# A change to a kernel

A Trainium2 kernel in raw Bass. Each change is traced through the code before it is run; then its result is given, and at the end why.

## The inputs

From the reference program:

~~~python
D_MODEL = 1024
BATCH = 1
SEQ = 512
DEPTH = 2
GRID_W = 64
CTX_LEN = 256
N_MIXERS = 2
N_GLA_LAYERS = (DEPTH + 1) // 2
N_MLA_LAYERS = DEPTH // 2
EPS = 1e-6
GLA_HEADS = 4
GLA_DK = D_MODEL // 2 // GLA_HEADS
GLA_DV = D_MODEL // GLA_HEADS
GLA_GATE_RANK = 16
GLA_GATE_NORMALIZER = 16.0
GLA_CHUNK = 64
GLA_IN = 2 * GLA_HEADS * GLA_DK + 2 * GLA_HEADS * GLA_DV
MLA_HEADS = 8
MLA_NOPE = 128
MLA_ROPE = 64
MLA_QK = MLA_NOPE + MLA_ROPE
MLA_V = 128
MLA_Q_RANK = 384
MLA_KV_RANK = 256
MLA_DOWN = MLA_Q_RANK + MLA_KV_RANK + MLA_ROPE
ROPE_THETA = 10000.0
ROPE_FREQS = MLA_ROPE // 4
Q_BLOCK = 128
D_FF = 2816
CONV_W = 3
HEAD_DIM = 64
SWA_Q_HEADS = 8
SWA_KV_HEADS = 2
WINDOW = 128
BLOCK = 128
DIFF_HEADS = 4
DIFF_QK_DIM = 64
DIFF_V_DIM = 2 * DIFF_QK_DIM
D_FF_2 = ((8 * D_MODEL // 3 + 127) // 128) * 128
CONV_WIDTH = 3
NEG = -1e30
SWA_Q = SWA_Q_HEADS * HEAD_DIM
SWA_KV = SWA_KV_HEADS * HEAD_DIM
DIFF_Q = DIFF_HEADS * 2 * DIFF_QK_DIM
DIFF_V = DIFF_HEADS * DIFF_V_DIM
def setup_inputs(seed=0):
    out = dict(first_inputs(seed))
    for name, value in second_inputs(seed + 1).items():
        if name != "x":
            out[name + "_2"] = value
    return out
def setup_inputs(seed=0):
    import zlib
    import numpy as np
    out = dict(_drawn_inputs(seed))
    spreads = {}
    factors = {'gla_gate_b': 4.126,
     'gla_out_norm': 4.358,
     'mla_q_lora_norm': 8.0,
     'mla_kv_lora_norm': 3.168,
     'mla_q_norm': 8.0,
     'mla_k_norm': 8.0,
     'ffn_conv_b': 3.029,
     'qn_a_2': 8.0,
     'kn_a_2': 8.0,
     'sink_2': 8.0,
     'qn_b_2': 5.516,
     'kn_b_2': 5.922,
     'lk2_2': 4.175,
     'subln_2': 3.916,
     'g_ffn_2': 3.25,
     'conv_b_2': 4.673}
    for name, (base, spread) in spreads.items():
        noise = np.random.default_rng([zlib.crc32(name.encode()), seed]).standard_normal(out[name].shape)
        drawn = base * np.exp(spread * noise) if base else spread * noise
        out[name] = __import__('jax').numpy.asarray(drawn.astype(out[name].dtype))
    for name, factor in factors.items():
        out[name] = (out[name] * factor).astype(out[name].dtype)
    return out
~~~

## The kernel

This version passes the check below. Parts that the changes do not touch are left out, as marked.

~~~python
# ... lines 1 to 3 stand in the diff
from concourse import mybir
F32 = mybir.dt.float32
F32R = mybir.dt.float32r
I32 = mybir.dt.int32
ALU = mybir.AluOpType
ACT = mybir.ActivationFunctionType
AX = mybir.AxisListType
P = 128
D = 1024
DT = D // P
NX, NC_ = 512, 256
NT = NX + NC_
SEG_X, SEG_C = (0, NX), (NX, NT)
ALL, ONLY_X = (SEG_X, SEG_C), (SEG_X,)
EPS = 1e-6
FF = 2816
FT = FF // P
FH = FT // 2
CHUNK = 64
GH = 4
NCH = NT // CHUNK
NTT = NT // P
# ... lines 26 to 32 stand in the diff
MLA_T, SECOND_T = 99, (195, 289)
LN_EXP_SET = 6
SILU_SET = 18
LAMBDA_INIT = [0.8 - 0.6 * float(np.exp(-0.3 * l)) for l in range(2)]
C_ID, C_ONE, C_BLK, C_LAM, C_FIX = 0, 128, 256, 384, 392
PC_COS, PC_SIN, PC_MASK = 128, 640, 1152
PC_SCAN, PC_FWD, PC_BWD = 0, 768, 896
PC = 1536
def constants():
    fix = np.zeros((P, C_FIX), np.float32)
    fix[:, C_ID:C_ID + P] = np.eye(P)
    fix[:, C_ONE:C_ONE + P] = 1.0
    for b in range(2):
        fix[64 * b:64 * b + 64, C_BLK + 64 * b:C_BLK + 64 * b + 64] = 1.0
    for l in range(2):
        fix[:, C_LAM + l] = -LAMBDA_INIT[l]
        fix[:, C_LAM + 2 + l] = 1.0 - LAMBDA_INIT[l]
    fix[:, C_LAM + 5] = EPS
    i = np.arange(P)
    gla = np.zeros((P, PC), np.float32)
    gla[:, PC_SCAN:PC_SCAN + NT] = (np.arange(NT) % CHUNK != 0)
    gla[:, PC_FWD:PC_FWD + P] = i[:, None] <= i[None, :]
    gla[:, PC_BWD:PC_BWD + P] = i[:, None] >= i[None, :]
    def rotary(angle):
        t = np.zeros((P, PC), np.float32)
        two = np.concatenate([angle, angle]).astype(np.float64)
        sign = np.where(i % 2 == 0, -1.0, 1.0)[:, None]
        t[:, PC_COS:PC_COS + NX] = np.cos(two)
        t[:, PC_SIN:PC_SIN + NX] = sign * np.sin(two)
        return t
    tok = np.arange(NX)
    f = np.arange(64)
    inv = (np.float32(10000.0) ** (-np.arange(16, dtype=np.float32) / np.float32(16))).astype(np.float32)
    where = np.where((f // 32)[:, None] == 0, (tok // 64)[None, :], (tok % 64)[None, :]).astype(np.float32)
# ... lines 67 to 72 left out
def wait(eng, point):
    if point is not None:
# ... lines 75 to 77 left out
        self.sems, self.n, self.passed = sems, {k: 0 for k in sems}, []
    def at(self, name, lag=0, on=None):
# ... lines 80 to 84 left out
    def out(self, name, by=1):
        self.n[name] += by
        self.passed = [*self.passed[-1:], self.at(name)]
        return self.sems[name], by
# ... lines 89 to 182 left out
        "xt": np.ascontiguousarray(x.T.reshape(DT, P, NT).transpose(1, 0, 2).reshape(P, DT * NT)),
        "vectors": np.ascontiguousarray(np.concatenate([f(g) for _, _, f in VECTORS], axis=0).T),
        "ada_first": np.ascontiguousarray(ada[0:ADA_FIRST].reshape(4, 4, P, 1024).transpose(0, 2, 1, 3).reshape(4, P, 4096)),
        "ada": np.ascontiguousarray(g["w_ada"].reshape(2, 1024, 48, P).transpose(0, 2, 3, 1).reshape(ADA_STEPS, P, 1024)[[vector_rows(b) for b in range(ADA_STEPS - ADA_FIRST)]]),
        "c_rows": np.ascontiguousarray(np.broadcast_to(np.concatenate([g["c"].reshape(-1), g["c_ctx"].reshape(-1)]), (P, 2048))),
        "gate_w2": both_gates(g["gla_gate_w2"][0], g["gla_gate_b"][0]),
        "weights": np.concatenate([in_tile_order(f(g)) for _, _, f in weight_tiles()]),
        "const": constants(),
    }
def mla_specs(QN0, QR0, MK0, MV0):
    s = [dict(kind="norm", latent="q", k=3, dmas=2, segs=ONLY_X, half=True, dim=64, gain="qn_rope",
              dst=QR0 + j * NX, rope=QR0 + j * NX) for j in range(4)]
    s += [dict(kind="norm", latent="q", k=3, dmas=1, segs=ONLY_X, half=False, dim=P, gain="qn_nope",
               dst=QN0 + h * NX) for h in range(8)]
    s += [dict(kind="norm", latent="kv", k=2, dmas=1, segs=ALL, half=False, dim=P, gain="kn_nope",
               dst=MK0 + h * NT) for h in range(8)]
    s += [dict(kind="turn", latent="kv", k=2, dmas=1, segs=ALL, dst=MV0 + h * P, pitch=D) for h in range(8)]
    return s
def second_specs(QA0, KA0, VA0, QB0, KB0, VB0):
    def normed(dst, gain, dmas=1):
        return dict(kind="norm", k=8, dmas=dmas, segs=ONLY_X, half=True, dim=64, gain=gain, dst=dst, rope=dst)
    def turned(dst, pitch):
        return dict(kind="turn", k=8, dmas=1, segs=ONLY_X, dst=dst, pitch=pitch)
    s = [normed(QA0 + j * NX, "qn_a", 2) for j in range(4)]
    s += [normed(KA0, "kn_a"), turned(VA0, P)]
    s += [normed(QB0 + m * NX, "qn_b") for m in range(4)]
    s += [normed(KB0 + m * NX, "kn_b") for m in range(4)]
    s += [turned(VB0 + m * P, NX) for m in range(4)]
    return s
def build(nc, A, out):
    ctx = ExitStack()
    with ctx:
        def sb(name, shape, dt=F32):
# ... lines 216 to 226 stand in the diff
        CF = sb("fixed_constants", [P, C_FIX])
        CP = sb("phase_constants", [P, PC])
        MOD = sb("modulation", [P, 2 * 48 * 2])
        GAIN = sb("norm_gains", [P, 64])
        CS = sb("silu_c", [P, 2 * DT + 30])
        ADA_IN = sb("modulation_weights", [P, 1024])
        ST = sb("row_stats", [P, 64])
        DEC = sb("chunk_decay", [P, 2, 7 * NCH])
        LAM = sb("lambdas", [P, 8])
        G1S = sb("ones_gate", [P, DT])
        VT = sb("vectors", [P, N_VEC])
        col, n_cols = {}, 0
        for name, n, _ in VECTORS:
            col[name] = n_cols
            n_cols += n
        def v_(name, i=0, n=1):
            return VT[:, col[name] + i:col[name] + i + n]
        SINK = v_("sinks", 0, 16)
        ROWS = [k for k, _, _ in weight_tiles()]
        N_TILES = len(ROWS)
# ... lines 247 to 252 stand in the diff
        def seg_n(s):
            return s[1] - s[0]
        def pair(q):
            return PSF[:, q * 1024 + 128:q * 1024 + 128 + NT]
        def flat(q):
            return PSF[:, q * 1024:q * 1024 + NT]
        def pieces(segs):
            return ((0, HALF), (HALF, HALF)) if segs is ALL else ((0, NX),)
        def width(segs):
            return NT if segs is ALL else NX
        def lin_at(t, segs, slots, upper=0):
            if segs is ALL:
                return pair((t + upper) % slots)
            if slots == 4:
# ... lines 267 to 277 stand in the diff
            return AR[:, start:start + size]
        def hi_of(nt):
            return lambda k, a=0, n=None: r_(k * nt + a, n or nt)
        def lo_of(nt):
            return lambda k, a=0, n=None: r_(8 * nt + k * nt + a, n or nt)
        ADA0 = 12288
        def ada_weights(s):
            return f_(ADA0 + s * 1024, 1024)
        MIX_BLOCKS, FFN_BLOCKS, FFN_LEAD = 32, 48, 4
        C_ROWS = (24576, 29184)
        def ada_block(b):
            if b < MIX_BLOCKS:
                return f_(C_ROWS[0] + 2048 + b % 4 * 1024, 1024)
            return ADA_IN[:, :] if b % 2 else f_(C_ROWS[1] + 2048, 1024)
        V0, W0, QK0, R0, W2_0, Z1_0 = 18432, 0, 12288, 24576, 30720, 31744
        ACT0 = 12288
        CN0, LC0, QN0, QR0, MK0, MV0, KPE0, PT0 = 3072, 12288, 12288, 10240, 16384, 22528, 28672, 29440
        CNQ0 = PT0
        RAW0 = 24576
        def halves(ap):
            return ap.rearrange("p (a b) -> p a b", a=2)
# ... lines 299 to 305 stand in the diff
            state_done upd o_done o_taken sq_made on_made ot_done gated u_made silu_made prod_made act_hi act_ready
            tail_sum tail_rs tail_made rot_in0 rot_in1 kpe_in rope_made lat_sq lat_sum kpe_squared cn_done kpe_made
            nm_made e_made p_made tp_done pt_made pv_done y_hi y_done od_made
            lam_in lam_sum lam_exp sub_rs zero_made raw_hi raw_done raw_scaled dve_gate""".split()
        sems = {n: ctx.enter_context(nc.semaphore(n)) for n in names}
        def conv_col(kind, l, tap, part, half, i):
            if kind == 1:
                return v_("conv_w", l * 132 + tap * 44 + part * FT + half * FH + i)
            return v_("conv_w2", l * 66 + tap * FT + half * FH + i)
        def bias_col(kind, l, part, half, i):
            if kind == 1:
                return v_("conv_b", l * 44 + part * FT + half * FH + i)
            return v_("conv_b2", l * 22 + half * FH + i)
        GLA_ORDER = [[4, 5, 0, 1, 2, 3], [5, 4, 3, 2, 1, 0]]
        def gla_tile(h, j):
            return AF[:, W0 + (h % 2 * 8 + j) * NT:W0 + (h % 2 * 8 + j + 1) * NT]
        def gate_sums(h, d):
            return gla_tile(h, 4 + d) if h else T[:, 4 + d, :]
        def key_gates(h, d):
            return gla_tile(h, 2 + d) if h else T[:, 2 + d, :]
        def keys(h, d):
            return key_gates(h, d)
        def queries(h, d):
            return gla_tile(h, d) if h else gate_sums(h, d)
        def decay(h, kind):
            return DEC[:, h % 2, kind * 2 * NCH:(kind + 1) * 2 * NCH].rearrange("p (d c) -> p d c", d=2)
        def tile_decay(h):
            return DEC[:, h % 2, 6 * NCH:7 * NCH].rearrange("p (d t) -> p d t", d=2)
        def r_tile(h, v):
            return R0 + (2 * h + v) * NT
        def y_tile(h, v):
            return QK0 + (h + 4 * v) * NT
        def work(d):
            return PSF[:, 2560 + d * NT:2560 + (d + 1) * NT]
        def normed_piece(t):
            return T[:, 4 + t // 3, t % 3 * 256:t % 3 * 256 + 256]
        def mixed(h):
            return AF[:, W0 + (h % 2 * 8 + 6) * NT:W0 + (h % 2 * 8 + 8) * NT].rearrange("p (a n) -> p a n", a=2)[:, :, NT // 2:NT]
        GATED = [T[:, 2, :], ADA_IN[:, 0:NT]]
        STATE = [T[:, 3, 0:512], SQSUM[:, 0:512]]
        LATENTS = ((3, NX, LC0, 384, CNQ0), (2, NT, LC0 + 3 * NX, 256, CN0), (1, NT, LC0 + 3 * NX + 2 * NT, 64, None))
        E1 = [T[:, 2 + n, :] for n in range(4)]
        KV_ROOT, KPE_ROOT, KPE_SQ = (f_(a, NT) for a in (6144, 9216, 8448))
        KV_BUFS = [X[:, 3 * t:3 * t + 3, NX:NT] for t in range(2)]
# ... lines 350 to 356 stand in the diff
        PT1 = [AF[:, PT0 + i * NT:PT0 + (i + 1) * NT] for i in range(4)]
        PTB = AF[:, PT2:PT2 + 2048].rearrange("p (t q) -> p t q", q=NX)
        BAND = 9
        def band_step(n):
            return 2 * (n - BAND) if BAND <= n < 18 else None
        def window(q):
            return max(0, q - 1), min(3, q + 1) - max(0, q - 1) + 1
        block = ctx.enter_context(nc.Block())
        const, weights = A["const"], A["weights"]
        NFIX = [C_FIX + i * PC for i in range(4)]
        @block.sync
# ... lines 368 to 377 stand in the diff
            for n in range(4):
                sp.dma_start(f_(ADA0 + n * 4096, 4096), A["ada_first"][n]).then_inc(*C.out(f"ada_in{n}", 16))
            def load_block(b):
                held = 4 if b < MIX_BLOCKS else 2
                if b >= held and not MIX_BLOCKS <= b < MIX_BLOCKS + held:
                    sp.wait_ge(sems["mod_made"], 2 + b - held + 1)
                sp.dma_start(ada_block(b), A["ada"][b]).then_inc(*C.out(f"block_in{b % held}" if b < MIX_BLOCKS else f"late_in{b % 2}", 16))
            def swap_rows(to, dst, landed):
                for row in range(2):
                    sp.dma_start(to[row:P:2, :], AF[1 - row:P:2, dst:dst + NX]).then_inc(*C.out(landed, 16))
            def swap(dst, made, turned):
                sp.wait_ge(sems["tail_made"], made)
                r = turned % 2
                if turned >= 2:
# ... lines 392 to 405 stand in the diff
            for t in range(3):
                load(t)
            sp.dma_start(CP[:, :], const[:, NFIX[0]:NFIX[0] + PC]).then_inc(*C.out("pc_dma", 16))
            sp.dma_start(AF[:, W2_0:W2_0 + 512], A["gate_w2"]).then_inc(*C.out("w2_dma", 16))
            sp.wait_ge(sems["ada_done"], ADA_FIRST)
            sp.dma_start(f_(C_ROWS[0], 2048), A["c_rows"]).then_inc(*C.out("rows_in", 16))
            for b in range(4):
                load_block(b)
            for t in range(3, N_TILES):
                load(t)
                for b in (2 * t - 2, 2 * t - 1):
                    if b < MIX_BLOCKS:
                        load_block(b)
                if t == FFN_T[0] + 3:
                    sp.dma_start(f_(C_ROWS[1], 2048), A["c_rows"]).then_inc(*C.out("rows_in", 16))
                if 0 <= t - FFN_T[0] - FFN_LEAD < FFN_BLOCKS:
                    load_block(MIX_BLOCKS + t - FFN_T[0] - FFN_LEAD)
                if t == GLA_OUT + 4:
                    sp.wait_ge(*C.next("o_done", GH))
                    sp.dma_start(CP[:, :], const[:, NFIX[1]:NFIX[1] + PC]).then_inc(*C.out("pc_dma", 16))
                swap_for(t)
                if t == FFN_T[1]:
                    sp.wait_ge(sems["rope_made"], MLA_ROPES)
                    sp.dma_start(CP[:, :], const[:, NFIX[2]:NFIX[2] + PC]).then_inc(*C.out("pc_dma", 16))
            C.n["free_v"] = 4 * 68 + 2 * 8 - 8
            for m in range(DT):
                sp.wait_ge(*C.next("free_v"))
                sp.dma_start(out[:, m * NX:(m + 1) * NX], X[:, m, 0:NX]).then_inc(*C.out("out_dma", 16))
            sp.wait_ge(*C.at("out_dma"))
        @block.tensor
        def _(pe):
            C = Counts(sems)
            ident, ones, blk = CF[:, C_ID:C_ID + P], CF[:, C_ONE:C_ONE + P], CF[:, C_BLK:C_BLK + P]
            mm = pe.matmul
            def linear(n, segs, hi, lo, free, slots, ready=None, between=None, upper=0):
                tiles = range(C.n["lin_done"], C.n["lin_done"] + n)
                for t in tiles:
                    pe.wait_ge(sems["w_lo"], t + 1)
                    wait(pe, C.at(free, lag=slots - 1))
                    C.n[free] += 1
                n_k = ROWS[tiles[0]]
                for k in range(n_k):
                    if ready is not None:
                        pe.wait_ge(*ready(k))
                    c = slice(k * P, (k + 1) * P)
                    for t in tiles:
                        for a, (w, x) in enumerate(((w_hi(t), hi), (w_hi(t), lo), (w_lo(t), hi))):
# ... lines 453 to 455 left out
                        if k == n_k - 1:
                            last.then_inc(*C.out("lin_done"))
                    if between is not None:
# ... lines 459 to 463 left out
            def norm_sum(segs):
                dst = pair(C.n["lin_done"] % 4) if segs is ALL else PS[:, 4, :]
# ... lines 466 to 472 left out
            pe.wait_ge(*C.next("setup_dma", 32))
# ... lines 474 to 512 left out
            for m in range(1, 24):
# ... lines 514 to 516 left out
                if m == 18:
                    pe.wait_ge(*C.at("vt_done"))
                    pe.wait_ge(*C.next("w2_dma", 16))
# ... lines 520 to 535 left out
            def gla_scores(h):
# ... lines 537 to 541 left out
                for n, group in enumerate((((0, t) for t in range(4)), ((1, t) for t in range(4)), ((d, t) for t in (4, 5) for d in range(2)))):
# ... lines 543 to 554 left out
            for h in range(GH):
# ... lines 556 to 562 left out
                def carried(j):
                    for d in range(2):
                        t = GLA_ORDER[d][j]
                        pe.wait_ge(sems["upd"], first + 2 * (j - 1) + d + 1)
                        last = mm(PS[:, t // 2, t % 2 * 256:t % 2 * 256 + 256], queries(h, d)[:, t * P:(t + 1) * P],
                                  STATE[d][:, (j - 1) % 2 * 256:(j - 1) % 2 * 256 + 256], start=False,
                                  stop=(GLA_ORDER[1 - d].index(t) <= j), skip_group_check=True)
# ... lines 570 to 607 left out
            def ffn(segs, raw=False):
                nt = width(segs)
                hi, lo = (raw_hi, raw_lo) if raw else (hi_of(nt), lo_of(nt))
                a_hi = lambda k, a, n: r_(ACT0 + k * nt + a, n)
                a_lo = lambda k, a, n: r_(ACT0 + FH * nt + k * nt + a, n)
                if raw:
# ... lines 614 to 617 left out
                for half in range(2):
                    for m in range((1 if raw else 2) * (half == 0), 2 * FH):
# ... lines 620 to 622 left out
            class Tail:
                def __init__(self):
                    self.n = 0
                def stage2(self, spec, behind):
# ... lines 627 to 631 left out
                    if spec["kind"] == "norm":
                        if spec["segs"] is ALL:
# ... lines 634 to 640 left out
            def pipeline(specs, lin):
                tail = Tail()
                for n in range(len(specs) + 1):
                    if n < len(specs):
                        lin(n, specs[n])
                    if n >= 1:
                        tail.stage2(specs[n - 1], int(n < len(specs)))
            norm_sum(ALL)
            linear(2, ONLY_X, hi, lo, "free_a", 2, progress("h_done", 8))
            def latent_sum(m):
# ... lines 651 to 657 left out
                src = KPE_SQ if m == 2 else SQSUM
                for s, n in pieces(segs):
                    last = mm(dst[:, s:s + n], blk if m == 2 else ones, src[:, s:s + n], start=True, stop=True)
# ... lines 661 to 666 left out
            specs = mla_specs(QN0, QR0, MK0, MV0)
# ... lines 668 to 681 left out
            pipeline(specs, lin)
            pe.wait_ge(*C.at("tail_sum", on="tail_made"))
            pe.wait_ge(sems["rope_made"], MLA_ROPES)
# ... lines 685 to 737 left out
            specs = second_specs(QA0, KA0, VA0, QB0, KB0, VB0)
# ... lines 739 to 741 left out
            for l in range(2):
# ... lines 743 to 746 left out
                first, t0 = C.n["free_a"], C.n["lin_done"]
                tails, turns, normed = C.n["tail_sum"], MLA_ROPES + ROPES * l, MLA_NORMS + 13 * l
                base, fed = C.n["nm_made"], C.n["y_done"]
                def taken_from(n):
                    if specs[n]["kind"] == "norm":
                        pe.wait_ge(sems["tail_rs"], normed + sum(s["kind"] == "norm" for s in specs[:n + 1]))
                    else:
                        pe.wait_ge(sems["tail_made"], tails + n + 1)
                def tail(n):
# ... lines 756 to 758 left out
                    if specs[n]["kind"] == "norm":
# ... lines 760 to 806 left out
                def between(n):
                    p = band_step(n)
                    def at(k):
                        if n == 0 and k == 3:
                            sums()
                        if p is not None:
# ... lines 813 to 819 left out
                        if n and k == (3 if p is None else 5):
                            tail(n - 1)
                        if p is not None:
# ... lines 823 to 832 left out
                pe.wait_ge(sems["rope_made"], turns + ROPES)
# ... lines 834 to 877 left out
                        scores(n + 2)
                    if n % 4 == 1:
                        if n > 4:
                            square_sum(n // 4 - 1)
                        return
                    if n % 4 == 2:
                        values(n - 2)
                    if n:
                        values(n - 1)
                scores(0)
                scores(1)
                tail(17)
                ready = progress("y_done", 4)
                for m in range(8):
                    linear(1, ONLY_X, hi2, lo2, "free_v", 2, ready if m == 0 else None,
                           lambda k: difference(m, k), t0)
                values(15)
                square_sum(3)
                for name in ("nm_made", "e_made", "p_made", "pt_made"):
                    C.n[name] += 16
                residual(ONLY_X, lambda k, a, n: hi2(k + 4, a, n), lambda k, a, n: lo2(k + 4, a, n), progress("y_done", 4), 2, 4)
                ffn(ONLY_X, True)
        @block.scalar
        def _(act):
            C = Counts(sems)
            eps = CF[:, C_LAM + 5:C_LAM + 6]
            def step(out_, in_, func, signal, after=None, **kw):
                wait(act, after or C.before_last())
                act.activation(out_, in_, func, **kw).then_inc(*C.out(signal))
            def load_set(which):
                act.add_instruction(mybir.InstLoadActFuncSet(name=nc.get_next_instruction_name(), act_func_set_id=which))
            def inverse_root(dst, src, dim, signal):
                step(dst, src, ACT.Ln, "act_own", scale=1.0 / dim, bias=eps)
                step(dst, dst, ACT.Exp, signal, after=C.at("act_own"), scale=-0.5)
# ... lines 912 to 918 stand in the diff
                C.n["lin_done"] += 1
                split_to(t + 2)
                return t
            def norm(segs, shift, dim=D):
                t, nt = C.n["lin_done"], width(segs)
                load_set(LN_EXP_SET)
                act.wait_ge(*C.next("sum_done"))
                inverse_root(T[:, 2, 0:nt], pair(t % 4) if segs is ALL else PS[:, 4, :], dim, "rs_made")
                for k in range(DT):
                    act.wait_ge(*C.next("t_made"))
                    for s in segs:
                        step(r_(k * nt + s[0], seg_n(s)), T[:, (0, 1, 3)[k % 3], s[0]:s[1]], ACT.Identity,
                             "h_hi" if s is segs[-1] else "act_own", bias=shift(k, s))
                    if k == 2:
                        split_to(t + 2)
            def factor():
                load_set(LN_EXP_SET)
                act.wait_ge(*C.next("sum_done"))
                inverse_root(RS, halves(PS[:, 4, :]), D, "rs_made")
            def residual(segs, squares, gain=None):
                nt, added = width(segs), C.n["sq_added"]
                for m in range(8):
                    ahead()
                    C.n["free_v"] += 1
                    if squares:
                        square(m, X[:, m, 0:nt], nt, added, C.at("free_v"))
                    if gain is not None:
                        step(r_(RAW0 + m * NX, NX), X[:, m, 0:NX], ACT.Identity, "raw_hi", scale=gain(m), bias=v_("zero"))
                if squares:
                    C.n["sq_added"] += 6
            def square(m, x, nt, added, ready):
                wait(act, ready)
                if m >= 3:
                    act.wait_ge(sems["sq_added"], added + m - 2)
                step(T[:, 4 + m % 2, 0:nt] if m else SQSUM[:, 0:nt], x, ACT.Square, "res_sq")
            def ffn_up(kind, l, half, segs):
                nt = width(segs)
                for i in range(FH):
                    raw = kind == 2
                    for part in range(2):
# ... lines 959 to 961 left out
                        if kind == 1 or part == 0:
                            if raw:
                                act.wait_ge(*C.next("raw_scaled"))
                            else:
                                act.wait_ge(*C.at("lin_done"))
                            step(T[:, part, 0:nt], SCALED[i % 2] if raw else lin_at(t, segs, 4), ACT.Identity, "u_made",
# ... lines 968 to 970 left out
                    if kind == 1 or raw:
# ... lines 972 to 985 left out
            act.wait_ge(*C.next("setup_dma", 32))
            act.wait_ge(*C.next("zero_made"))
            for s, nm in enumerate(("c", "cc")):
                step(CS[:, s:2 * DT:2], v_(nm, 0, 8), ACT.Silu, "cs_made")
            act.wait_ge(*C.next("x_dma", 16))
# ... lines 991 to 993 left out
            def mod_shift(l, kind):
                base = l * 96 + (0 if kind == 0 else 24) * 2
                return lambda k, s: MOD[:, base + 2 * k + (0 if s is SEG_X else 1):base + 2 * k + (0 if s is SEG_X else 1) + 1]
# ... lines 997 to 1013 left out
            def chunk_ends(h):
                for d, at in enumerate((63, 0)):
# ... lines 1016 to 1024 left out
            def silu_rows(n):
                act.wait_ge(*C.next("rows_in", 16))
                step(f_(C_ROWS[n], 2048), f_(C_ROWS[n], 2048), ACT.Silu, "rows_silu")
            silu_rows(0)
            for m in range(25):
                t = ahead()
                act.wait_ge(*C.at("lin_done"))
                src = lin_at(t, ALL, 2)
                if m == 17:
                    act.wait_ge(sems["mod_made"], 2 + MIX_BLOCKS)
                if m == 0:
                    step(f_(Z1_0, NT), src, ACT.Identity, "free_a", bias=v_("gate_one"))
                elif m <= 8:
                    step(f_(QK0 + (m - 1) * NT, NT), src, ACT.Copy, "free_a")
                elif m <= 16:
                    if m >= 11:
                        act.wait_ge(*C.next("tr_done"))
                    step(T[:, (m - 1) % 2, :], src, ACT.Copy, "free_a")
                else:
                    step(f_(R0 + (m - 17) * NT, NT), src, ACT.Silu, "free_a")
# ... lines 1045 to 1093 left out
            def pipeline(specs, slots, latents):
                for n in range(len(specs) + 1):
                    latents(n)
                    if n < len(specs):
                        par, sp_ = n % 2, specs[n]
                        t = ahead()
                        act.wait_ge(*C.at("lin_done"))
                        wait(act, C.at("tail_sum", on="tail_made"))
                        src, nt = lin_at(t, sp_["segs"], slots), width(sp_["segs"])
                        if sp_["kind"] == "norm":
                            step(T[:, par, 0:nt], src, ACT.Square, "act_own")
                            step(T[:, 2 + par, 0:nt], src, ACT.Copy, "free_a")
                        else:
                            step(T[:, par, 0:nt], src, ACT.Copy, "free_a")
                    if n >= 1:
                        par, sp_ = (n - 1) % 2, specs[n - 1]
                        C.n["tail_sum"] += 1
                        if sp_["kind"] == "norm":
                            act.wait_ge(*C.at("tail_sum"))
                            nt = width(sp_["segs"])
                            src = pair(2 + par) if sp_["segs"] is ALL else PS[:, 4 + 2 * par, :]
                            inverse_root(T[:, 4 + par, 0:nt], src, sp_["dim"], "tail_rs")
# ... lines 1116 to 1139 left out
            for m in range(6):
                t = ahead()
                act.wait_ge(*C.at("lin_done"))
# ... lines 1143 to 1176 left out
            specs = second_specs(QA0, KA0, VA0, QB0, KB0, VB0)
            SC = 0.125
            for l in range(2):
# ... lines 1180 to 1184 left out
                def squared(n):
# ... lines 1186 to 1188 left out
                    step(T[:, n % 2, 0:NX], T[:, 2 + n % 2, 0:NX], ACT.Square if specs[n]["kind"] == "norm" else ACT.Copy, "free_a")
                def tail_root(n):
                    if specs[n]["kind"] != "norm":
# ... lines 1192 to 1215 left out
                for n in range(1, 18):
                    squared(n - 1)
                    p = band_step(n)
                    if p is not None and p >= 6 and p % 4 == 2:
                        outputs((p - 6) // 4)
                    if p is None:
                        tail_root(n - 1)
                    ahead()
                    if p is not None:
# ... lines 1225 to 1227 left out
                    if p is not None:
# ... lines 1229 to 1276 left out
        def _(dve):
# ... lines 1278 to 1282 left out
            def split_to(last):
                while C.n["w_lo"] <= min(last, N_TILES - 1):
                    t = C.n["w_lo"]
                    dve.wait_ge(sems["w_hi"], t + 1)
                    step(tt, "w_lo", w_lo(t), raw(t), w_hi(t).bitcast(F32), ALU.subtract)
            def ahead():
                t = C.n["lin_done"]
                C.n["lin_done"] += 1
                split_to(t + 2)
                return t
            def norm(segs, gain, shift):
                t, nt = C.n["lin_done"], width(segs)
                wait(dve, C.at("dve_own"))
                dve.wait_ge(*C.next("rs_made"))
                def scaled(k):
                    for s in segs:
                        step(stt, "t_made" if s is segs[-1] else "dve_own", T[:, (0, 1, 3)[k % 3], s[0]:s[1]], X[:, k, s[0]:s[1]],
                             gain(k, s), T[:, 2, s[0]:s[1]], ALU.mult, ALU.mult)
                scaled(0)
                for k in range(DT):
# ... lines 1303 to 1305 left out
                    for s in segs:
                        step(stt, "h_done" if s is segs[-1] else "dve_own", r_(8 * nt + k * nt + s[0], seg_n(s)),
# ... lines 1308 to 1320 left out
            def modulation(b):
                rows, late = vector_rows(b), b >= MIX_BLOCKS
                dve.wait_ge(sems["rows_silu"], 1 + late)
# ... lines 1324 to 1333 left out
            def residual(segs, gate, squares, upper=0, gain=None):
                nt = width(segs)
                for m in range(8):
                    late_modulation(C.n["lin_done"])
                    t = ahead()
                    dve.wait_ge(*C.at("lin_done"))
                    for s in segs:
                        x = X[:, m, s[0]:s[1]]
                        step(stt, "free_v" if s is segs[-1] else "dve_own", x, lin_at(t, segs, 4, upper)[:, s[0]:s[1]], gate(m, s), x,
# ... lines 1343 to 1345 left out
                    if gain is not None and m:
# ... lines 1347 to 1349 left out
                if gain is not None:
                    raw_low(7, gain)
            def conv(kind, l, half, i, part, segs, src):
                marks = []
                for s in segs:
                    n = seg_n(s)
                    u, b = T[:, part, s[0]:s[1]], src[:, s[0]:s[1]]
                    step(stt, "dve_own", u[:, 1:n], b[:, 0:n - 1], conv_col(kind, l, 0, part, half, i), u[:, 1:n], ALU.mult, ALU.add)
                    marks.append(C.at("dve_own"))
                for s, mark in zip(segs, marks):
                    n = seg_n(s)
                    u, b = T[:, part, s[0]:s[1]], src[:, s[0]:s[1]]
                    step(stt, "free_v" if s is segs[-1] else "dve_own", u[:, 0:n - 1], b[:, 1:n],
                         conv_col(kind, l, 2, part, half, i), u[:, 0:n - 1], ALU.mult, ALU.add, after=mark)
            def ffn_up(kind, l, half, segs):
                nt = width(segs)
                for i in range(FH):
                    raw = kind == 2
                    for part in range(2):
                        late_modulation(C.n["lin_done"])
                        t = ahead()
                        src = lin_at(t, segs, 4)
                        if raw and part == 0:
                            dve.wait_ge(*C.at("lin_done"))
                            src = SCALED[i % 2]
                            step(tt, "raw_scaled", halves(src), halves(lin_at(t, segs, 4)), RS, ALU.mult)
                        if kind == 1 or part == 0:
                            dve.wait_ge(*C.next("u_made"))
                            conv(kind, l, half, i, part, segs, src)
                        else:
                            dve.wait_ge(*C.at("lin_done"))
# ... lines 1381 to 1385 left out
                    if raw:
# ... lines 1387 to 1401 left out
            dve.wait_ge(*C.next("setup_dma", 32))
# ... lines 1403 to 1424 left out
            def mod_gain(l, kd):
                def g(k, s):
                    a = ((l * 2 + kd) * 2 + (0 if s is SEG_X else 1)) * 8 + k
                    return GAIN[:, a:a + 1]
                return g
            def mod_col(l, tile):
                def g(m, s):
                    a = 2 * m + (l * 96 + 2 * tile + (0 if s is SEG_X else 1))
# ... lines 1433 to 1437 left out
            def log_gates(h):
                for d in range(2):
                    dve.wait_ge(*C.next("l_made"))
                    src = gla_tile(h, d) if h else key_gates(h, d)
                    step(stt, "z_taken", key_gates(h, d), work(d), 0.0, src, ALU.min, ALU.subtract)
# ... lines 1443 to 1475 left out
            for t in range(24):
# ... lines 1477 to 1484 left out
                if t == 20:
                    log_gates(0)
                    dve.wait_ge(*C.next("pc_dma", 16))
# ... lines 1488 to 1531 left out
            dve.wait_ge(sems["lin_done"], 25)
# ... lines 1533 to 1549 left out
                    running_sum(h + 1, 1)
                if h:
                    gated(h - 1)
                update(h, 4)
                if ahead_of:
                    decayed(h + 1)
                if h:
                    low(h - 1)
            gated(GH - 1)
            low(GH - 1)
            residual(ALL, mod_col(0, 16), True, 3)
            ffn(1, 0, ALL, mod_gain(0, 1), mod_col(0, 24), mod_col(0, 40))
            gains(1, 0)
            gains(1, 1)
            def rotate(dst, key=False):
                r = (C.n["rope_made"] - 1) % 2
                dve.wait_ge(*C.next("kpe_in" if key else f"rot_in{r}", 32))
                step(tt, "dve_own", SQSUM[:, 0:NX], KPE_TURNED if key else ROTATED[r], CP[:, PC_SIN:PC_SIN + NX], ALU.mult)
                step(tt, "dve_own", f_(dst, NX), f_(dst, NX), CP[:, PC_COS:PC_COS + NX], ALU.mult)
                step(tt, "rope_made", f_(dst, NX), f_(dst, NX), SQSUM[:, 0:NX], ALU.add, after=C.at("dve_own"))
            def pipeline(specs, latents):
                for n in range(len(specs) + 1):
                    latents(n)
                    if n < len(specs):
                        ahead()
                    if 1 <= n <= len(specs):
                        par, s_ = (n - 1) % 2, specs[n - 1]
                        C.n["tail_sum"] += 1
                        nt = width(s_["segs"])
                        if s_["kind"] == "norm":
                            dve.wait_ge(*C.next("tail_rs"))
                            step(stt, "tail_made", f_(s_["dst"], nt), T[:, 2 + par, 0:nt], v_(s_["gain"]), T[:, 4 + par, 0:nt],
                                 ALU.mult, ALU.mult)
                        else:
# ... lines 1584 to 1591 stand in the diff
                dve.wait_ge(*C.next("lat_sq", n_t))
                for t in range(1, n_t):
                    step(tt, "lat_sum" if t == n_t - 1 else "dve_own", SQSUM[:, 0:nt],
                         T[:, 0, 0:nt] if t == 1 else SQSUM[:, 0:nt], T[:, t, 0:nt], ALU.add, after=None if t == 1 else C.at("dve_own"))
            def latent(m):
                n_t, nt, base, _, dst = LATENTS[m]
                dve.wait_ge(*C.next("rs_made"))
                for t in range(n_t):
                    buf = T[:, 3 if t % 2 == 0 else 5, 0:nt]
                    step(stt, "t_made", buf, f_(base + t * nt, nt), v_("q_lora", t), T[:, 4, 0:nt], ALU.mult, ALU.mult)
                    dve.wait_ge(*C.next("h_hi"))
                    a = dst + t * nt
                    step(tt, "cn_done", r_(a + 1536, nt), buf, r_(a, nt).bitcast(F32), ALU.subtract)
            def latents(n):
                _, nt, base, _, dst = LATENTS[1]
                if n == 0:
                    dve.wait_ge(*C.next("rs_made"))
                    for t in range(2):
                        step(stt, "t_made", KV_BUFS[t], thirds(f_(base + t * nt, nt)), v_("kv_lora", t), thirds(KV_ROOT), ALU.mult, ALU.mult)
                if n == 1:
                    dve.wait_ge(*C.next("rs_made"))
                    step(stt, "kpe_made", f_(KPE0, nt), f_(LATENTS[2][2], nt), v_("kn_rope"), KPE_ROOT, ALU.mult, ALU.mult)
                if n == 2:
                    for t in range(2):
# ... lines 1616 to 1622 stand in the diff
                ahead()
                if m == 2:
                    latent_sum(0)
                if m == 3:
                    latent(0)
                if m == 4:
                    latent_sum(1)
            pipeline(mla_specs(QN0, QR0, MK0, MV0), latents)
            SC = float(192) ** -0.5
            def negated_max(n):
                b = n % 2
                if b == 0:
                    dve.wait_ge(*C.next("sc_done"))
                step(dve.reduce_max, "dve_own", ST[:, 16 * b:16 * b + 1], flat(2 + b), AX.X)
                step(ts, "nm_made", ST[:, 16 * b + 1:16 * b + 2], ST[:, 16 * b:16 * b + 1], -SC, None, ALU.mult, after=C.at("dve_own"))
            def probs(n):
                b = n % 2
                dve.wait_ge(*C.next("e_made"))
                step(dve.reciprocal, "dve_own", ST[:, 16 * b + 3:16 * b + 4], ST[:, 16 * b + 2:16 * b + 3])
                step(ts, "p_made", E1[n % 4], E1[n % 4], ST[:, 16 * b + 3:16 * b + 4], None, ALU.mult, after=C.at("dve_own"))
            def low(h):
                dve.wait_ge(*C.next("y_hi"))
                step(tt, "y_done", r_(8 * NX + h * NX, NX), PS[:, 2 + h % 2, :], r_(h * NX, NX).bitcast(F32), ALU.subtract)
            C.n["sc_done"] = 3 * GH
            for p in range(18):
                ended = 2 * (p // 4 - 1) if p > 4 and p % 4 == 1 else None
                if p < 16:
                    negated_max(2 * p)
                    negated_max(2 * p + 1)
                if ended is not None:
                    low(ended)
                if p < 16:
                    probs(2 * p)
                    probs(2 * p + 1)
                if ended is not None:
# ... lines 1658 to 1660 left out
            specs = second_specs(QA0, KA0, VA0, QB0, KB0, VB0)
            one = lambda m, s: G1S[:, 0:1]
            dve.wait_ge(*C.next("pc_dma", 16))
            for l in range(2):
# ... lines 1665 to 1700 left out
                def scaled(n):
                    dve.wait_ge(sems["lin_done"], t0 + n + 1)
                    step(tt, "raw_scaled", halves(T[:, 2 + n % 2, 0:NX]), halves(lin_at(t0 + n, ONLY_X, 2, t0)), RS, ALU.mult,
                         after=C.at("tail_made") if n >= 2 else None)
                def tail(n):
                    s_ = specs[n]
# ... lines 1707 to 1714 left out
                for n in range(1, 19):
# ... lines 1716 to 1719 left out
                    if p is not None and p < 16:
                        maxima(p)
                    if p is not None and p >= 6 and p % 4 == 2:
                        low((p - 6) // 4)
                    if n < 18 and p is not None:
                        ahead()
                    if n >= 2 and (specs[n - 2]["kind"] == "norm" or n < BAND + 1):
                        tail(n - 2)
                    if n >= 4 and specs[n - 4].get("rope") is not None:
                        rotate(specs[n - 4]["rope"])
                    if n < BAND:
                        ahead()
                    if p is not None and p < 16:
                        probs(p)
                    if n >= BAND and specs[n - 1]["kind"] != "norm":
                        tail(n - 1)
                    if p is not None and p + 1 < 16:
# ... lines 1737 to 1761 left out
                for n in range(16):
# ... lines 1763 to 1767 left out
                    else:
                        dve.wait_ge(*C.at("lin_done"))
# ... lines 1770 to 1783 left out
def kernel(**inputs):
    import concourse.bacc as bacc
    from concourse.bass_utils import run_bass_kernel_spmd
# ... lines 1787 to 1796 left out
~~~

## The check

Each version is built for the chip and then run in the instruction-level simulator with its race detector on. The run must end, and the outputs must be finite and agree with the reference within bounds. A version can fail by a data race, a semaphore race, a deadlock, NaN or inf, wrong values, a read of memory that it has not written, or a refusal by the build. The simulator fills memory that was never written with NaN and refuses most reads of bytes that still belong to an earlier tile. The race detector takes semaphore waits and drains, with what follows from them, as order. Queue order serves between TensorE's matmuls and transposes, except in the row-tile case below; on another engine it does not order a compute instruction's write after an earlier compute instruction's read, whatever the distance. It also counts as data races, when nothing orders them, two engines on one PSUM bank and 32-partition quadrant, reads included; two matmuls from different row tiles of one tiling mode into one bank and quadrant; and two Pool instructions in which different Q7 cores both read or both write the same 16 partitions, the cores being counted from each operand's start partition. A wait on an engine's compute instruction covers its earlier compute instructions. Most reads of SBUF or PSUM bytes last written under another tensor's name are refused, padding included.

## Change 1, to the kernel above

~~~diff
--- before.py
+++ after.py
@@ -1,3 +1,4 @@
+import collections
 from contextlib import ExitStack
 import numpy as np
 import concourse.bass as bass
@@ -26,7 +27,8 @@
 LIFT = 20
 SLOT = FH * P
 ARENA = 32768
-N_SLOT = 3
+RING = 3 * SLOT
+N_IN = 6
 GLA_OUT = 25
 ADA_FIRST, ADA_STEPS = 16, 96
 FFN_T = (33, 135)
@@ -216,11 +218,11 @@
             return ctx.enter_context(nc.sbuf_tensor(name, shape, dt))
         as_loaded = ExitStack()
         AF = as_loaded.enter_context(nc.sbuf_tensor("arena", [P, ARENA], F32))
-        RAW = as_loaded.enter_context(nc.sbuf_tensor("w_raw", [P, N_SLOT * SLOT], F32))
+        RAW = as_loaded.enter_context(nc.sbuf_tensor("w_raw", [P, RING], F32))
         as_loaded.close()
         AR = sb("arena_r", [P, ARENA], F32R)
-        WL = sb("w_lo", [P, N_SLOT * SLOT], F32R)
-        WH = sb("w_hi", [P, N_SLOT * SLOT], F32R)
+        WL = sb("w_lo", [P, RING], F32R)
+        WH = sb("w_hi", [P, RING], F32R)
         X = sb("X", [P, DT, NT])
         T = sb("temps", [P, 6, NT])
         SQSUM = sb("square_sum", [P, NT])
@@ -247,6 +249,17 @@
         START = [0]
         for k in ROWS:
             START.append(START[-1] + k * P * P)
+        PLACE, FREED, held = [], [], collections.deque()
+        for t, k in enumerate(ROWS):
+            at = PLACE[-1] + ROWS[t - 1] * P if t else 0
+            if at + k * P > RING:
+                at = 0
+            last = t - N_IN
+            while held and PLACE[held[0]] < at + k * P and PLACE[held[0]] + ROWS[held[0]] * P > at:
+                last = max(last, held.popleft())
+            held.append(t)
+            PLACE.append(at)
+            FREED.append(last + 1)
         PS = ctx.enter_context(nc.psum_tensor("psum", [P, 8, 512], F32))
         PSF = PS[:, :, :].rearrange("p b n -> p (b n)")
         HALF = NT // 2
@@ -267,11 +280,11 @@
                 return PS[:, upper + t % 4, :]
             return PS[:, (upper + 2 * (t - upper)) % 4, :] if upper else PS[:, 2 * (t % 2), :]
         def raw(t):
-            return RAW[:, t % N_SLOT * SLOT:t % N_SLOT * SLOT + ROWS[t] * P]
+            return RAW[:, PLACE[t]:PLACE[t] + ROWS[t] * P]
         def w_hi(t):
-            return WH[:, t % N_SLOT * SLOT:t % N_SLOT * SLOT + ROWS[t] * P]
+            return WH[:, PLACE[t]:PLACE[t] + ROWS[t] * P]
         def w_lo(t):
-            return WL[:, t % N_SLOT * SLOT:t % N_SLOT * SLOT + ROWS[t] * P]
+            return WL[:, PLACE[t]:PLACE[t] + ROWS[t] * P]
         def f_(start, size):
             return AF[:, start:start + size]
         def r_(start, size):
@@ -299,7 +312,7 @@
         RS = X[:, 0:2, NX:NT]
         SCALED = [ADA_IN[:, 0:NX], ADA_IN[:, NX:2 * NX]]
         QA0, KA0, VA0, QB0, KB0, VB0, PT2, E2 = 8192, 10240, 10752, 11264, 13312, 15360, 17408, 19456
-        names = """setup_dma x_dma pc_dma w_in0 w_in1 w_in2 ada_in0 ada_in1 ada_in2 ada_in3 rows_in rows_silu block_in0 block_in1 block_in2 block_in3 late_in0 late_in1 out_dma w2_dma
+        names = """setup_dma x_dma pc_dma w_in0 w_in1 w_in2 w_in3 w_in4 w_in5 ada_in0 ada_in1 ada_in2 ada_in3 rows_in rows_silu block_in0 block_in1 block_in2 block_in3 late_in0 late_in1 out_dma w2_dma
             ready act_own dve_own w_hi w_lo lin_done free_a free_v
             tr_done cs_made ada_done ada_turned rows_made mod_made res_sq sq_added sum_done rs_made t_made h_hi h_done
             vt_done z_shared z_done z_taken l_made b_made exps_made ends_made ks_made lk_made qk_made q2_made kt_done kt_made sc_done mt_made
@@ -350,7 +363,7 @@
         def thirds(ap):
             return ap.rearrange("p (a b) -> p a b", a=3)
         ROOTS_AHEAD = 4
-        MLA_ROPES, ROPES, ROPE_LAG = 5, 13, 4
+        MLA_ROPES, ROPES, ROPE_AT = 5, 13, (8, 10, 12, 14)
         MLA_TAILS = 28
         KPE_TURNED = f_(8448, NX)
         ROTATED = [ADA_IN[:, 0:NX], ADA_IN[:, NX:2 * NX]]
@@ -368,10 +381,10 @@
         def _(sp):
             C = Counts(sems)
             def load(t):
-                if t >= N_SLOT:
-                    sp.wait_ge(sems["lin_done"], t - N_SLOT + 1)
+                if FREED[t] > 0:
+                    sp.wait_ge(sems["lin_done"], FREED[t])
                 src = weights[START[t]:START[t + 1]].rearrange("(p n) -> p n", p=P)
-                sp.dma_start(raw(t), src).then_inc(*C.out(f"w_in{t % N_SLOT}", 16))
+                sp.dma_start(raw(t), src).then_inc(*C.out(f"w_in{t % N_IN}", 16))
             sp.dma_start(CF[:, :], const[:, 0:C_FIX]).then_inc(*C.out("setup_dma", 16))
             sp.dma_start(VT[:, :], A["vectors"]).then_inc(*C.out("setup_dma", 16))
             sp.dma_start(X[:, :, :].rearrange("p k n -> p (k n)"), A["xt"]).then_inc(*C.out("x_dma", 16))
@@ -392,14 +405,14 @@
                     sp.wait_ge(sems["rope_made"], turned)
                 swap_rows(ROTATED[r], dst, f"rot_in{r}")
             def swap_for(t):
-                n = t - MLA_T - 4
+                n = t - MLA_T - 7
                 if n == 0:
                     sp.wait_ge(sems["kpe_made"], 1)
                     swap_rows(KPE_TURNED, KPE0, "kpe_in")
-                if 0 <= n < 4:
-                    swap(mla[n]["rope"], n + 1, n)
+                if n in (1, 3, 5, 7):
+                    swap(mla[n // 2]["rope"], n // 2 + 1, n // 2)
                 for l in range(2):
-                    n = t - SECOND_T[l] - 5
+                    n = t - SECOND_T[l] - 6
                     if 0 <= n < 18 and second[n].get("rope") is not None:
                         swap(second[n]["rope"], MLA_TAILS + 18 * l + n + 1, 4 + ROPES * l + sum(s.get("rope") is not None for s in second[:n]))
             mla, second = mla_specs(QN0, QR0, MK0, MV0), second_specs(QA0, KA0, VA0, QB0, KB0, VB0)
@@ -912,7 +925,7 @@
             def split_to(last):
                 while C.n["w_hi"] <= min(last, N_TILES - 1):
                     t = C.n["w_hi"]
-                    act.wait_ge(sems[f"w_in{t % N_SLOT}"], 16 * (t // N_SLOT + 1))
+                    act.wait_ge(sems[f"w_in{t % N_IN}"], 16 * (t // N_IN + 1))
                     step(w_hi(t), raw(t), ACT.Copy, "w_hi")
             def ahead():
                 t = C.n["lin_done"]
@@ -1584,8 +1597,8 @@
                             dve.wait_ge(*C.at("tail_sum"))
                             rows = AF[:, s_["dst"]:s_["dst"] + nt // P * s_["pitch"]].rearrange("p (t v) -> p t v", v=s_["pitch"])[:, :, 0:P]
                             step(cp, "tail_made", rows, flat(2 + par)[:, 0:nt].rearrange("p (t v) -> p t v", v=P))
-                    if n >= ROPE_LAG and specs[n - ROPE_LAG].get("rope") is not None:
-                        rotate(specs[n - ROPE_LAG]["rope"])
+                    if n in ROPE_AT:
+                        rotate(specs[ROPE_AT.index(n)]["rope"])
             norm(ALL, mod_gain(1, 0), mod_col(1, 0))
             def latent_sum(m):
                 nt, n_t = NX if m == 0 else NT, 3 - m
@@ -1616,7 +1629,7 @@
                         dve.wait_ge(*C.next("h_hi"))
                         a = dst + t * nt
                         step(tt, "cn_done", thirds(r_(a + 1536, nt)), KV_BUFS[t], thirds(r_(a, nt).bitcast(F32)), ALU.subtract)
-                if n == ROPE_LAG:
+                if n == 6:
                     dve.wait_ge(*C.next("pc_dma", 16))
                     rotate(KPE0, True)
             for m in range(6):
~~~

### Trace

1. Hunks in order.
 - Import of `collections`.
 - `N_SLOT = 3` becomes `RING = 3 * SLOT` and `N_IN = 6`.
 - `RAW`, `WL`, `WH` are sized by `RING`.
 - `PLACE`, `FREED` and the deque `held` are computed in Python from `ROWS`.
 - `raw`, `w_hi`, `w_lo` index by `PLACE[t]`.
 - Semaphores `w_in3` to `w_in5` are added.
 - `ROPE_LAG` becomes `ROPE_AT = (8, 10, 12, 14)`.
 - `load` waits for `lin_done >= FREED[t]` and posts `w_in{t % N_IN}`.
 - `swap_for` uses offsets 7 and 6, with MLA swaps at n = 1, 3, 5, 7.
 - ACT's `split_to` waits on the six semaphores.
 - DVE rotations follow `ROPE_AT`, and the key rotation is at n = 6.

2. Space and names. `SLOT = FH * P` = 11 * 128 = 1408, so `RING` = 4224 elements, equal to the old `N_SLOT * SLOT`. No tensor grows. `RAW` is loaded by DMA before ACT reads it, and `WH` and `WL` keep their writers. No operand changes engine or memory.

3. Semaphore count. Tile 0 posts `w_in0` to 16 and tile 6 to 32. ACT waits for `16 * (t // 6 + 1)`, which is 16 for t = 0, 32 for t = 6 and 48 for t = 12. Can tile t+6's DMA be in flight with tile t's on one semaphore? `last = t - N_IN` makes `FREED[t] >= t - 5`, so tile t is issued only after `lin_done` has counted tile t-6, whose matmuls needed its landed weights. The full 16 has arrived each time. This closes.

4. Rows of the tiles. The arena views and constants give the order. 25 GLA projections read 8 blocks of `D`, and 8 output tiles from `GLA_OUT = 25` read 8 blocks, reaching `FFN_T[0] = 33`. Each FFN half has `2 * FH` = 22 up tiles of k = 8, then 8 down tiles of k = `FH` = 11 (`a_lo` starts `FH * nt` after `a_hi`). Two halves make 60 tiles, ending at 93; 6 latent tiles then reach `MLA_T = 99`, which agrees. So tiles 0 to 54 have k = 8 and tile 55 is the first with k = 11. `weight_tiles` itself is left out, but these counts fit the printed constants.

5. Placement, in units of P, ring of 33.
 - t = 0, 1, 2, 3: 0, 8, 16, 24 (the last ends at 32).
 - t = 4: 32 + 8 = 40 > 33, so 0. `held[0]` is tile 0, which overlaps; last = 0, `FREED[4]` = 1.
 - t = 5: at 8, pops tile 1, `FREED` = 2.
 - Up to t = 54 the place is 8 * (t % 4), and each tile pops tile t-4, so `FREED[t]` = t - 3.
 For equal sizes the front of the deque is always the overlapped tile.

6. Conversion order in that regime. ACT's `ahead()` for tile t calls `split_to(t + 2)`, writing the place of tile t-2. The DMA of t+2 waited for `lin_done >= t - 1`, meaning tiles through t-2 are complete, and ACT waits on that DMA's `w_in`. The overwrite of `WH` is ordered behind PE's last read. This holds through tile 54.

7. The size change. At t = 54: place 16, pop 50, and `held` is 51 (at 24), 52 (at 0), 53 (at 8), 54 (at 16). At t = 55, k = 11: at = 24, 24 + 11 = 35 > 33, so at = 0 and the range is [0, 11). Does the loop release 52 and 53?
 `while held and PLACE[held[0]] < at + k * P and PLACE[held[0]] + ROWS[held[0]] * P > at:`
 The front is tile 51 at [24, 32). 24 < 11 is false, so the loop stops at once. Tiles 52 ([0, 8)) and 53 ([8, 16)) sit behind it and are never examined. `last` stays 55 - 6 = 49 and `FREED[55]` = 50. Reuse safe against tile 53 would need `lin_done >= 54`.

8. Does another wait supply the order? SP's previous load, tile 54, waited for 51, so tile 55's DMA follows tile 50 at least. Between them SP may issue `load_block(49)` with `wait_ge(mod_made, 2 + 49 - 2 + 1)`, which is 50. That makes SP follow DVE's modulation of block 47; the lines of `late_modulation` are left out. It may cover some readers of `RAW`, so the `RAW` conflict alone is not counted as certain.

9. The `WH` conflict does not rest on those lines. ACT in `ahead()` for tile 53 runs `split_to(55)`, so `step(w_hi(55), raw(55), ACT.Copy, "w_hi")` is issued before ACT's wait on tile 53's `lin_done`. Its only waits are ACT's own earlier ones (`lin_done` up to 53, covering tile 52), `w_in1` for tile 55, and what that DMA followed. It writes `WH[:, 0:1408]`. Tile 53's weights are `WH[:, 1024:2048]`, and PE reads them in `mm` for `lin_done` = 54. Elements 1024 to 1407 are written while nothing makes PE's read of tile 53 come first.

10. Could the hidden modulation wait close it by following tile 53's completion? DVE's `ahead()` for tile 53 also calls `split_to(55)`, waiting for `w_hi >= 56` and so for tile 55's DMA. If SP's `mod_made` wait needed DVE work after that point, DVE and SP would wait on each other. If it is satisfied earlier, DVE has only passed the `u_made` waits for tiles up to 52, behind ACT's `lin_done` waits. No wait orders tile 53's matmuls before the overwrite. `WL` has the same conflict through `step(tt, "w_lo", w_lo(t), ...)` on DVE.

11. Correction to a possible reading of step 7: `pe.wait_ge(sems["w_lo"], t + 1)` on PE protects only the read after a write. It gives tile 53 no protection against tile 55, since its threshold of 54 is already met before tile 55 is split.

12. Remaining places. In MLA the swap for j is issued at load t = 99 + 7 + 2j + 1, waiting for `tail_made` j + 1; DVE rotates at n = 8 + 2j after that tail. Swap 2 waits for `rope_made >= 2`. That count includes the key rotation at n = 6 and `rotate(specs[0])` at n = 8, so the `ROTATED[0]` reader is done. Loads at t = 110 need `lin_done` of about 105 or more, before DVE's n = 10 needs anything newer, subject to placement. Nothing here fails earlier than tile 55.

13. Weighing. Semaphore reuse, space and the uniform tiles hold. The deque stops at a non-overlapping tail tile, so the first 11-block tile is loaded and split over live weights. This is met in the first FFN, independent of data. The values may also come out wrong, but the unordered accesses to `WH`, `WL` and likely `RAW` are what the race detector should meet first. A data race is forecast.

Verdict before the run: it fails with a data race (chance of passing: 5 in 100).

### Result

The version failed with a data race.

~~~text
RaceCondition: Single-core race (core 0)
WRITE(w_raw) without proper synchronization with prior op READ(w_lo) which is PE instruction #2938, but this WRITE is only synchronized with PE instructions through #2932. The current op is SDMA packets on HWDGE queue of SP (qSPDynamicHW) engines 0,1,2,3,4,5,6,7,8,9,10,11,12,13,14,15 (#117 on engine 0).
Prior Instruction I-4310 :  PE Matmult out=[dt.float32@psum_set+512:[[4096, 128], [1, 384]]] in=[dt.float32r@arena_r_set+384:[[32768, 128], [1, 384]], dt.float32r@w_lo_set:[[4224, 128], [1, 128]]] start_tensor_calc=False stop_tensor_calc=False tile_size=(128, 128) tile_position=(0, 0) 
Current Instruction I-267 :  SP DMACopy wait:S[lin_done]>=50 out=[dt.float32@w_raw_set:[[4224, 128], [1, 1408]]] in=[dt.float32@in_weights_set+7208960:[[1408, 128], [1, 1408]]] queue=qSPDynamicHW mode=Copy oob_is_err=True cce_op=AluOpType.bypass single_packet=False ant_dge_precooked=True  update:S[w_in1]+=16
~~~

## Trying a fix

Step 7 found this: the SP write of 1408 elements at `w_raw` 0, waiting `lin_done` >= 50, is tile 55. The racing PE read of `w_lo` is of a tile hidden behind the deque's front. The repair must test every held tile; the placement can stay.

~~~diff
--- before.py
+++ after.py
@@ -256,6 +256,7 @@
                 at = 0
             last = t - N_IN
-            while held and PLACE[held[0]] < at + k * P and PLACE[held[0]] + ROWS[held[0]] * P > at:
-                last = max(last, held.popleft())
+            for u in held:
+                if PLACE[u] < at + k * P and PLACE[u] + ROWS[u] * P > at:
+                    last = max(last, u)
             held.append(t)
             PLACE.append(at)
~~~

`FREED[55]` becomes 54, and every later load waits for the newest tile on its elements. Older entries left in `held` only give smaller maxima. The new risk is a deadlock: tiles 55, 56, 87 and 88, among others, now wait for the tile two before them, where the old slots waited for three before. PE can finish that tile with weights already split, unless a left-out line groups three tiles or defers activation work. The first-layer norms keep distance three. A pass is likely. Chance of passing: 77 in 100.

The patched version passed the check.

The pass confirms that testing every entry of `held` removes the race and that the feared deadlock does not arise. It cures the fault: `FREED[55]` becomes 54, so tile 53 must finish first. Tile 55 and some later tiles now wait for the tile two before, because the places they take require it. The try gives distance three for the first-layer norms, but tile 35, which the norm before tile 33 splits, takes the place of tile 31, so its distance is four. That leaves more room, not less. The forecast's exception for left-out lines was a guess. No printed place shows the slip again. The patched version was not run on a chip.

## Why change 1 failed

`as_loaded.close()` releases `w_raw` before `w_lo` is allocated with the same size, so the two share bytes, and a DMA into `w_raw` must come after PE's last read of the weights there. In the original kernel the fixed slots with `t - N_SLOT + 1` ensured it. The reported read starts at element 0 of `w_lo`, which is the place of tile 52, and `FREED[55]` = 50 waits only for tiles up to 49, because the release loop stopped at tile 51.

A chip could be harmed too: the Trainium skill's DMA page says that any semaphore wait happens on the issuing sequencer before dispatch, and this wait admits the DMA too early.

The trace in hindsight. The trace's forecast of a data race was right, and step 7 decided it with the printed threshold of 50. Step 2 treated `RAW` and `WL` by name and missed that they share bytes. That is why the checker names a DMA write against a PE read, a pair that step 8 does not name, since it weighs the DMA only against readers of `RAW`. Step 8 left open what the left-out `late_modulation` might cover; the message shows that it did not cover this read. The `WH` overlap of step 9 follows from the code but was not reported. The patched version lacks it, because its load waits for 54.

To carry over. When fixed slots become a ring with tiles of several sizes, run the release loop at the first size change and wrap, since a skipped tail can leave a non-overlapping tile at the queue's front. List every tensor name that shares the ring's bytes.
